# A change to a kernel

A Trainium2 kernel in raw Bass. Each change is traced through the code before it is run; then its result is given, and at the end why.

## The inputs

From the reference program:

~~~python
D_MODEL = 1024
BATCH = 1
SEQ = 1024
DEPTH = 1
DEC_BATCH = 8
DEC_SEQ = 1
PAST_LEN = 8192
PAGE_SIZE = 128
N_MEM = 256
CHUNK = 64
CONV_W = 4
EPS = 1e-6
GDN_HEADS = 8
GDN_DK = 128
GDN_DV = 128
GDN_QK = GDN_HEADS * GDN_DK
GDN_V = GDN_HEADS * GDN_DV
GDN_CONV_CH = 2 * GDN_QK + GDN_V
SSM_DINNER = 2 * D_MODEL
SSM_HEADDIM = 64
SSM_HEADS = SSM_DINNER // SSM_HEADDIM
SSM_GROUPS = 8
SSM_DSTATE = 128
SSM_BC = SSM_GROUPS * SSM_DSTATE
SSM_CONV_CH = SSM_DINNER + 2 * SSM_BC
X_HEADS = 4
X_HEADDIM = D_MODEL // X_HEADS
D_FF = 4 * D_MODEL
IN_SPLITS = (GDN_CONV_CH, GDN_V, GDN_HEADS, GDN_HEADS, SSM_DINNER, SSM_CONV_CH, SSM_HEADS, D_MODEL, D_MODEL)
IN_COLS = GDN_CONV_CH + GDN_V + 2 * GDN_HEADS + SSM_DINNER + SSM_CONV_CH + SSM_HEADS + 2 * D_MODEL
kernel_name = "hybrid_gdn_ssd_memxattn_step"
~~~

The reference program's inputs, by name, type and shape:

~~~text
x_prompt: float32 [1, 1024, 1024]
x_sample: float32 [8, 1, 1024]
mem_prompt: float32 [1, 256, 1024]
state_gdn_conv: float32 [1, 8, 3, 3072]
state_gdn: float32 [1, 8, 8, 128, 128]
state_ssm_conv: float32 [1, 8, 3, 4096]
state_ssm: float32 [1, 8, 32, 64, 128]
cache_mem_k: float32 [1, 8, 256, 4, 256]
cache_mem_v: float32 [1, 8, 256, 4, 256]
g_mix: float32 [1, 1024]
w_in: float32 [1, 1024, 12336]
gdn_conv_w: float32 [1, 4, 3072]
gdn_A_log: float32 [1, 8]
gdn_dt_bias: float32 [1, 8]
gdn_norm_w: float32 [1, 128]
w_gdn_up: float32 [1, 1024, 1024]
ssm_conv_w: float32 [1, 4, 4096]
ssm_conv_b: float32 [1, 4096]
ssm_dt_bias: float32 [1, 32]
ssm_A_log: float32 [1, 32]
ssm_D: float32 [1, 32]
ssm_norm_w: float32 [1, 2048]
w_ssm_up: float32 [1, 2048, 1024]
w_out: float32 [1, 1024, 1024]
g_mem: float32 [1, 1024]
w_mk: float32 [1, 1024, 1024]
w_mv: float32 [1, 1024, 1024]
g_x: float32 [1, 1024]
w_cq: float32 [1, 1024, 1024]
w_co: float32 [1, 1024, 1024]
g_ff: float32 [1, 1024]
w_ff_up: float32 [1, 1024, 4096]
w_ff_down: float32 [1, 4096, 1024]
g_final: float32 [1024]
~~~

## The kernel

This version passes the check below. Parts that the changes do not touch are left out, as marked.

~~~python
from contextlib import ExitStack
import concourse.bass as bass
from concourse import mybir
F32 = mybir.dt.float32
F32R = mybir.dt.float32r
ALU = mybir.AluOpType
ACT = mybir.ActivationFunctionType
AX_X = mybir.AxisListType.X
P = 128
def wait(eng, sem, value):
    if isinstance(value, int) and value <= 0:
        return
# ... lines 13 to 27 left out
    def before(self, name, it=0):
        b, n = self.place[name]
        return self.base[b] + it * self.per[b] + n
    def after(self, name, it=0):
# ... lines 32 to 53 left out
def hybrid_step(nc, io):
    x_prompt, x_sample, mem_prompt = io["x_prompt"], io["x_sample"], io["mem_prompt"]
    T, D = x_prompt.shape[1:]
    NB = x_sample.shape[0]
    NT = T + NB
    KT = D // P
    NC = T // P
# ... lines 61 to 68 left out
    SG_N = 8
    HPG = SH_N // SG_N
# ... lines 71 to 85 left out
    with ExitStack() as ctx:
        place = {}
        def sb(name, cols, rows=P):
# ... lines 89 to 103 left out
        ident = sb("ident", P)
        ones = sb("ones", P)
        triu = sb("triu", P)
        eps = sb("eps", 1)
# ... lines 108 to 137 left out
        cut = [0]
# ... lines 139 to 195 left out
        y8sq_ready, ysq_ready, yroot_ready, yrn_ready, ys_ready, bc8_ready = (
            sem(n) for n in ("y8sq_ready", "ysq_ready", "yroot_ready", "yrn_ready", "ys_ready", "bc8_ready"))
# ... lines 198 to 219 left out
        cut[0] = 0
# ... lines 221 to 243 left out
        cut[0] = XH_AT
# ... lines 245 to 247 left out
        cut[0] = 0
# ... lines 249 to 275 left out
        cut[0] = raw_at
# ... lines 277 to 283 left out
        cut[0] = 0
# ... lines 285 to 289 left out
        cut[0] = raw_at
# ... lines 291 to 293 left out
        cut[0] = 0
# ... lines 295 to 305 left out
        yo8 = [yt[:, 2 * T + q * NB:2 * T + (q + 1) * NB] for q in range(2)]
# ... lines 307 to 314 left out
        bc8 = table(2 * P)[0:NB, :]
        SST = [table(2 * P), gh[:, 0:2 * P]]
        shx, snw, ecs = table(2 * 17), table(2), table(NC * HPG)
        scw = table(4 * 29).rearrange("p (u r) -> p u r", u=4)
        ssq, srn = table(NC), table(NC)
        xdts, ysm, y8, sq8, r8, z8 = (table(2 * NB) for _ in range(6))
        assert tcut[0] <= (7 + NB) * P
        cut[0] = 0
# ... lines 323 to 343 left out
        M_N, XH_N = io["cache_mem_k"].shape[2], io["cache_mem_k"].shape[3]
# ... lines 345 to 347 left out
        cut[0] = KT * NT
# ... lines 349 to 381 left out
        wh, wl = ([wparts[:, (2 * part_ + i) * KT * P:(2 * part_ + i + 1) * KT * P] for i in range(2)]
                  for part_ in range(2))
# ... lines 384 to 391 left out
        cut[0] = KT * NT
# ... lines 393 to 413 left out
        names = ["rw", "tk0", "tk1", "s8", "tv0", "tv1",
                 "kk0", "kk1", "qk0", "qk1", "tq0", "tq1", "t8", "y0", "y1"]
# ... lines 416 to 427 left out
        names += [("od", 5), ("n8", 3), ("to0", 6), ("to1", 7)]
        gdn_plan = Banks(setup_plan.next_base(), names)
        FILL = {"rw": 8, "norm": 8, "turn": 8, "kkqk": 8, "scan": 4, "decode": 8, "level": 4}
        STEPS = ["rw", "norm", "turn", "kkqk"] + [f"level{L}" for L in range(1, 7)] \
            + [f"scan{c}" for c in range(NC)] + ["decode"]
        LAST_FILL = {"rw": 8, "norm": 6, "turn": 6, "kkqk": 4, "scan": 3, "decode": 0, "level": 0}
        def fills(step, table=FILL):
# ... lines 435 to 444 stand in the diff
        def sfills(step):
            n = lambda s: SFILL[s.rstrip("0123456789")]
            i = SSTEPS.index(step)
            return sum(n(s) for s in SSTEPS[:i]), sum(n(s) for s in SSTEPS[:i + 1])
        KV_N, MEM_T = 2 * KT, 2 * MT
        KFILL = {"cb": 12, "decode": 28, "norm": 16}
        KSTEPS = ["cb"] + [f"scan{c}" for c in range(NC)] + ["fs", "decode", "norm"]
# ... lines 452 to 454 left out
        assert kfills("norm")[1] == KV_N * KT
        mem_plan = Banks(ssm_plan.next_base(SG_N), ["xst", "xr8", "qt0", "qt1"])
# ... lines 457 to 477 left out
        W_KV = W_SSM + 6 * SG_N
# ... lines 479 to 483 left out
        A_KV = A_SSM + 18 * SG_N
# ... lines 485 to 499 left out
        SQ_F = SQ_SSM + 2 * SG_N
# ... lines 501 to 503 left out
        def cols(ap, c):
            return ap[:, c * P:(c + 1) * P]
        def half(ap, j):
            return ap[:, j * 512:(j + 1) * 512].rearrange("p (c i) -> p c i", c=4)
        def spread(col, n=P):
            return col.unsqueeze(2).broadcast_to([col.shape[0], col.shape[1], n])
        def per_chunk(mat, n):
            return mat.unsqueeze(1).broadcast_to([mat.shape[0], n, mat.shape[1]])
        SETUP_ENDS = 5
        @block.sync
        def _(sp):
# ... lines 515 to 524 left out
            for n, name in enumerate(["g_mix", "g_mem", "g_x", "g_ff"]):
# ... lines 526 to 576 left out
            def body(h, after):
                head_slab(h + 1, 1)
                wait(sp, sdec_stored, h * 16)
                sd_load(h)
                head_slab(h + 1, 2)
                wait(sp, qg_ready, h + 1)
                gb_load(h + 1)
                head_slab(h + 1, 3)
                if after:
                    head_slab(h + 2, 0)
# ... lines 587 to 641 left out
            def row_stores(g):
                sp.wait_ge(bank_taken[ssm_plan.bank("rw")], ssm_plan.after("rw", g))
# ... lines 644 to 650 left out
            def stores(g):
# ... lines 652 to 661 left out
                for q in range(2):
# ... lines 663 to 666 left out
                    sp.dma_start(tile[:, T:NT], yo8[q]).then_inc(yb_stored, 16)
# ... lines 668 to 686 left out
            def body(g, first, more, then):
                if not more:
                    sp.wait_ge(proj_full, 3 * W_KV)
                    sp.dma_start(memtok, mem_prompt[0].rearrange("(t p) c -> p t c", p=P)).then_inc(mem_loaded, 16)
                    kv_slab(1)
                row_stores(g)
                if not first:
                    stores(g - 1)
                if more:
                    ssm_slab(g + 1, 2)
                wait(sp, ssd_stored, 32 * g)
                ssd_load(g)
                if more:
                    ssm_slab(g + 1, 3)
                if not more:
                    kv_slab(2)
                csb_load(g, 3)
                if more:
                    ssm_slab(g + 1, 4)
                    ssm_slab(g + 1, 5)
                    csb_load(g + 1, 1)
                    csb_load(g + 1, 2)
                if then:
                    ssm_slab(g + 2, 0)
                elif more:
                    kv_slab(0)
                if more:
                    csb_load(g + 1, 0)
                if then:
                    ssm_slab(g + 2, 1)
# ... lines 717 to 727 left out
            sp.wait_ge(yb_stored, 64 * SG_N // 2)
# ... lines 729 to 742 left out
            sp.wait_ge(yb_stored, 64 * SG_N)
# ... lines 744 to 800 left out
            for q in range(FQ_N):
                part_ = slice(q * KT * P, (q + 1) * KT * P)
# ... lines 803 to 816 left out
        def _(pe):
            def hand(plan, name, it, mms):
                b = plan.bank(name)
                wait(pe, bank_taken[b], plan.before(name, it))
                for mm in mms(psum[:, b, :]):
                    last = mm
                last.then_inc(bank_full[b], 1)
            def taken(plan, name, it=0):
                pe.wait_ge(bank_taken[plan.bank(name)], plan.after(name, it))
# ... lines 826 to 931 left out
            def body(h, more):
                def fill(step, part=None):
                    a, z = fills(step, FILL if more else LAST_FILL)
                    if part is not None:
                        mid = (a + z) // 2
                        a, z = ((a, mid), (mid, z))[part]
                    if more:
                        qkvg(h + 1, a, z)
                    else:
                        gate_steps(a, z)
# ... lines 942 to 1080 left out
            def bcxz(g, m0, m1):
                project_parts(6 * g, W_SSM, m0, m1, lambda u, n: (proj_taken, 18 * g + (A_SSM + 3 * u + n - 2)),
                              6 * [(xh, xl)])
            bcxz(0, 24, 144)
            bT, xT0, xT1, cT = sconv
            def memory_rows():
                pe.wait_ge(memtok_scaled, MT)
                for m in range(MEM_T):
                    t, j, b = m // 2, m % 2, m % 3
                    wait(pe, memt_taken, m - 2)
                    for i in range(4):
                        mm = pe.transpose(psum[:, b, i * P:(i + 1) * P],
                                          memtok[:, t, (4 * j + i) * P:(4 * j + i + 1) * P], ident[:, :])
# ... lines 1094 to 1106 left out
            def memory_tokens():
                pe.wait_ge(proj_taken, A_UPB)
                for m in range(2 * MEM_T):
# ... lines 1110 to 1113 left out
                    for i in range(4):
                        at_k = (4 * j + i) * M_N + t * P
                        mm = pe.transpose(psum[:, m % 3, i * P:(i + 1) * P], src[:, at_k:at_k + P], ident[:, :])
# ... lines 1117 to 1141 left out
            def body(g, more):
                def fill(step):
                    if more:
                        bcxz(g + 1, *sfills(step))
                    elif step == "tx":
                        memory_rows()
                    elif step in KSTEPS:
                        keys_values(*kfills(step))
                pe.wait_ge(proj_taken, 18 * g + (A_SSM + 18))
                hand(G, "rw", g, lambda bk: (
                    pe.transpose(bk[0:11, u * P:(u + 1) * P], sraw[u][:, T:T + 11], ident[:, :]) for u in range(4)))
                fill("rw")
                pe.wait_ge(sx_ready, 4 * g + 1)
                for j in range(2):
                    hand(G, f"tb{j}", g, lambda bk, j=j: (
                        pe.transpose(cols(bk, i), cols(bT, 4 * j + i), ident[:, :]) for i in range(4)))
                fill("tb")
                pe.wait_ge(sx_ready, 4 * g + 3)
                for j in range(4):
                    hand(G, f"tx{j}", g, lambda bk, j=j: (
                        pe.transpose(cols(bk, i), cols(sconv[1 + i % 2], 2 * j + i // 2), ident[:, :])
                        for i in range(4)))
                fill("tx")
                pe.wait_ge(sx_ready, 4 * g + 4)
                hand(G, "t8", g, lambda bk: (
                    pe.transpose(bk[0:NB, i * P:(i + 1) * P], t[:, T:NT], ident[:, :]) for i, t in enumerate((bT, cT))))
# ... lines 1168 to 1171 left out
                fill("cb")
                taken(G, "tb1", g)
                taken(G, "tx3", g)
                for c in range(NC):
# ... lines 1176 to 1180 left out
                    def outputs(bk, c=c):
# ... lines 1182 to 1185 left out
                        if c:
                            taken(G, f"su{c - 1}", g)
                            yield pe.matmul(bk[:, 2 * P:4 * P], cols(cT, c), SST[c % 2], start=True, stop=True)
                    hand(G, f"y{c}", g, outputs)
                    if c == 1:
                        pe.wait_ge(z_ready, 2 * g + 2)
# ... lines 1192 to 1211 stand in the diff
                    for q in range(2)))
                if not more:
                    fill("norm")
                for p in range(4):
                    pe.wait_ge(ys_ready, NC * g + 2 * p + 2)
                    hand(G, f"to{p}", g, lambda bk, p=p: (
                        pe.transpose(cols(bk, i), yt[:, (2 * p + i % 2) * 2 * P + (i // 2) * P:][:, 0:P], ident[:, :])
                        for i in range(4)))
            body(0, True)
            with pe.Fori(1, SG_N - 1) as g:
                body(g, True)
            body(SG_N - 1, False)
# ... lines 1224 to 1228 left out
            for b in range(3, 6):
                pe.wait_ge(bank_taken[b], ssm_plan.next_base(SG_N)[b])
# ... lines 1231 to 1272 left out
            def project_all(base, before, hi, lo, ready=None, beside=()):
                for i in range(max(1, len(beside))):
                    project3(2 * i, base, lambda u, n: before(2 * i, u, n), hi, lo, ready if i == 0 else None)
                    if beside:
                        beside[i]()
                with pe.Fori(max(1, len(beside)), KT // 2) as pair:
# ... lines 1279 to 1283 left out
            project_all(W_CQ, lambda j, u, n: (sum_taken, V_CO - 2 + n) if isinstance(j, int) and j + u == 0 else
                        (proj_taken, 3 * j + (A_CQ + 3 * u + n - 2)), xBv, xlow0,
                        ready=lambda k: (xl_ready, k + 1), beside=(x_sums,))
# ... lines 1287 to 1289 left out
            for j in range(2):
                hand(G, f"qt{j}", 0, lambda bk, j=j: (
                    pe.transpose(bk[0:NB, i * P:(i + 1) * P], qT[:, (4 * j + i) * NT + T:(4 * j + i + 1) * NT],
                                 ident[:, :]) for i in range(4)))
# ... lines 1294 to 1307 left out
            for h, s in HALVES:
                pe.wait_ge(p_ready, 2 * h + s + 1)
                for t in range(MT):
                    hand(G, f"pt{t}_{h}{s}", 0, lambda bk, t=t, s=s: (
                        pe.transpose(cols(bk, c), pr[s][:, c, t * P:(t + 1) * P], ident[:, :]) for c in range(4)))
# ... lines 1313 to 1315 left out
                hand(G, f"st_{h}{s}", 0, lambda bk, s=s: (
                    pe.transpose(bk[0:XH_N, t * P:(t + 1) * P], s8[s][:, t, :], ident[:, :]) for t in range(MT)))
# ... lines 1318 to 1345 left out
            for q in range(FQ_N):
                base, v0, a0 = W_FU + 2 * KT * q, V_FU + V_Q * q, A_END + A_Q * q
                project_all(base, lambda j, u, n: (sum_taken, v0 - 2 + n) if isinstance(j, int) and j + u == 0 else
                            (proj_taken, 3 * j + (a0 + 3 * u + n - 2)), xFv, xlowv,
                            ready=(lambda k: (xl_ready, KT + k + 1)) if q == 0 else None,
                            beside=(ff_sums, ff_spread) if q == 0 else ())
# ... lines 1352 to 1361 left out
        def _(act):
# ... lines 1363 to 1366 left out
            def move(plan, name, it, dst, src, func=ACT.Copy, **kw):
                act.activation(dst, src(got(plan, name, it)), func, **kw).then_inc(bank_taken[plan.bank(name)], 1)
# ... lines 1369 to 1403 left out
            def roots_of(i):
# ... lines 1405 to 1408 left out
                if i == 2:
                    act.wait_ge(xs8_ready, 1)
                    root = act.activation(stat[0:NB, NC:NC + 1], stat[0:NB, NC:NC + 1], ACT.Sqrt, scale=1.0 / D,
                                          bias=eps[0:NB, :])
# ... lines 1413 to 1443 left out
            act.activation(rows72[64:72, :], raw72[64:72, :], ACT.Exp, scale=-1.0).then_inc(act_to_dve, 1)
# ... lines 1445 to 1479 left out
            def stores(h):
                act.wait_ge(bank_taken[G.bank("su7")], G.after("su7", h))
# ... lines 1482 to 1494 left out
            def gate_tile(pair, u, n):
                tg = (gbst if u % 2 else tgate)[u // 2]
                act.wait_ge(proj_full, 18 * pair + (3 * (W_UPA + u) + n + 1))
                act.activation(tg[:, n * GW:(n + 1) * GW], psum[:, n, 0:GW], ACT.Tanh, scale=0.5).then_inc(proj_taken, 1)
# ... lines 1499 to 1502 left out
            def body(h, first, more):
                def evac(step):
                    a, z = fills(step, FILL if more else LAST_FILL)
                    if more:
                        evacuate(h + 1, a // 8, z // 8)
                    else:
                        for m in range(a // 8, z // 8):
                            gate_tile(0, m // 3, m % 3)
# ... lines 1511 to 1514 left out
                act.wait_ge(bank_taken[G.bank("rw")], G.after("rw", h))
# ... lines 1516 to 1531 left out
                act.activation(kroot, krec, ACT.Sqrt).then_inc(kroot_ready, 1)
                act.wait_ge(dec_diff, h + 1)
                act.activation(dec1, dec1, ACT.Exp, scale=-1.0).then_inc(dec_exp, 1)
# ... lines 1535 to 1574 left out
                act.activation(oroot, osum, ACT.Sqrt).then_inc(oroot_ready, 1)
# ... lines 1576 to 1590 left out
            def gates(pair, first, last):
                def outputs_high(part_):
                    act.wait_ge(oa_stored, 16 * GH_N)
                    act.wait_ge(oa_loaded[part_], 16 * 4)
                    for k in range(4 * part_, 4 * part_ + 4):
                        act.activation(rounded(oah[:, k, :]), oraw[:, k, :], ACT.Copy).then_inc(oah_ready, 1)
                for u in range(2 if first else 0, 6):
                    for n in range(3):
# ... lines 1599 to 1607 left out
                        if first and (u, n) in ((2, 2), (3, 0)):
# ... lines 1609 to 1618 left out
            def evacuate(g, a, z):
                for m in range(a, z):
# ... lines 1621 to 1629 left out
                    else:
                        act.activation(zraw[u - 4][:, n * GW:(n + 1) * GW], psum[:, n, 0:GW], ACT.Copy, scale=0.5
                                       ).then_inc(proj_taken, 1)
            def stanh(g, u):
                if u < 4:
                    act.wait_ge(sconv_done, 4 * g + u + 1)
                    wait(act, stanh_used, 4 * g + u)
                    act.activation(stnh, sconv[u], ACT.Tanh).then_inc(stanh_ready, 1)
                else:
                    act.wait_ge(proj_taken, 18 * g + (A_SSM + 3 * u + 3))
                    if not (isinstance(g, int) and g == 0):
                        act.wait_ge(bank_full[G.bank("tz3")], G.after("tz3", g - 1))
                        act.wait_ge(yz_ready, 4 * g)
                    act.activation(zs[u - 4], zraw[u - 4], ACT.Tanh).then_inc(ztanh_ready, 1)
            for u in range(6):
# ... lines 1645 to 1647 left out
                if 0 < u < 5:
                    stanh(0, u - 1)
            stanh(0, 4)
            stanh(0, 5)
            p_out = io["p_ssm"][0, 0].rearrange("(i r) p n -> (r p) i n", r=2)
            def decays(g, q):
                act.wait_ge(csb_loaded[q % 3], 16 * g + 16 if q in (1, 2) else 32 * g + 16 * (q // 3 + 1))
                tile = mlq[q]
                for i in range(2 * HPG):
                    r, c = i // 2, 2 * q + i % 2
                    ins = act.activation(cols(tile, i), cols(tile, i), ACT.Relu, scale=-1.0,
                                         bias=shs[:, HPG * c + r:HPG * c + r + 1])
                ins.then_inc(relu_ready, 1)
                act.wait_ge(relu_ready, 4 * g + q + 1)
                act.activation(tile, tile, ACT.Exp, scale=-1.0).then_inc(sdec_exp, 1)
            def squares(g, c):
                act.wait_ge(yz_ready, 4 * g + c // 2 + 1)
                act.activation(xdd[:, 2 * P * c:2 * P * (c + 1)], yt[:, 2 * P * c:2 * P * (c + 1)], ACT.Square,
                               accum_out=ssq[:, c:c + 1]).then_inc(ysq_ready, 1)
            def memory_squares():
# ... lines 1668 to 1672 left out
                act.activation(mstat[:, :], mstat[:, :], ACT.Sqrt, scale=1.0 / D, bias=eps[:, :]).then_inc(mroot_ready, 1)
                act.wait_ge(mrn_ready, 1)
                for t in range(MT):
                    act.activation(memtok[:, t, :], memtok[:, t, :], ACT.Copy, scale=mrn[:, t:t + 1]
                                   ).then_inc(memtok_scaled, 1)
            def memory_rows():
                for m in range(MEM_T):
                    t, j, b = m // 2, m % 2, m % 3
                    act.wait_ge(memt_full, m + 1)
                    for i in range(4):
                        k = 4 * j + i
                        ins = act.activation(mn[:, k, t * P:(t + 1) * P], psum[:, b, i * P:(i + 1) * P], ACT.Copy,
                                             scale=vt[:, v_mem + k:v_mem + k + 1])
# ... lines 1686 to 1699 left out
            def body(g, first, more, then):
                def evac(step):
                    if more:
                        a, z = sfills(step)
                        evacuate(g + 1, a // 8, z // 8)
                    elif step in KSTEPS:
                        a, z = kfills(step)
                        keys_values(a // KT, z // KT)
                wait(act, srw_stored, 96 * g)
                wait(act, stf_stored, 32 * g)
                move(G, "rw", g, srw[0:11, :], lambda bk: bk[0:11, :])
                evac("rw")
                for j in range(2):
                    move(G, f"tb{j}", g, half(btok, j), lambda bk: bk.rearrange("p (c i) -> p c i", c=4))
                if not more:
                    memory_squares()
# ... lines 1716 to 1721 stand in the diff
                act.activation(ecs, shs[:, 0:NC * HPG], ACT.Exp).then_inc(ecs_ready, 1)
                decays(g, 1)
                evac("tx")
                if more:
                    high_weights((6 * g, W_SSM + 8))
# ... lines 1727 to 1733 stand in the diff
                        decays(g, 3)
                    if more and c in (2, 4, 6):
                        stanh(g + 1, c // 2 - 1)
                    if c >= 2:
# ... lines 1738 to 1766 stand in the diff
            with act.Fori(1, SG_N - 2) as g:
                body(g, False, True, True)
            body(SG_N - 2, False, True, False)
            body(SG_N - 1, False, False, False)
            for s_ in (ssd_stored, stf_stored):
                act.wait_ge(s_, 32 * SG_N)
            act.wait_ge(yb_stored, 64 * SG_N)
            act.wait_ge(srw_stored, 96 * SG_N)
# ... lines 1775 to 1777 left out
            def residual_tile(k, v0, accs, acc, sq, hi, gain):
# ... lines 1779 to 1781 left out
                if hi is not None:
                    act.activation(rounded(hi[:, k, :]), x1v[:, k, :], ACT.Copy, scale=vt[:, gain + k:gain + k + 1]
# ... lines 1784 to 1813 left out
            move(G, "xst", 0, xstat, lambda bk: bk[:, 0:9], ACT.Sqrt, scale=1.0 / D, bias=eps[:, :])
# ... lines 1815 to 1825 left out
            for j in range(2):
                move(G, f"qt{j}", 0, qtok[0:NB, j * 512:(j + 1) * 512], lambda bk: bk[0:NB, :])
            G = attn_plan
            def weights(h, s):
                act.wait_ge(mx_ready, 2 * h + s + 1)
                for i in range(2):
                    bk = got(G, f"sc{i}_{h}{s}")
                    for c in range(2):
                        n = 2 * i + c
                        ins = act.activation(pr[s][:, n, :], bk[:, c * M_N:(c + 1) * M_N], ACT.Exp,
                                             scale=xsc[:, 4 * s + n:4 * s + n + 1], bias=nmx[s][:, n:n + 1],
# ... lines 1837 to 1839 left out
                for i in range(2):
                    move(G, f"qb{i}_{h}{s}", 0, qrep[s][:, i * 512:(i + 1) * 512], lambda bk: bk)
            weights(0, 0)
            weights(0, 1)
            for h, s in HALVES:
                for t in range(MT):
                    move(G, f"pt{t}_{h}{s}", 0, PT[:, t, :], lambda bk: bk)
# ... lines 1847 to 1849 left out
                move(G, f"st_{h}{s}", 0, e4[s][0:XH_N, :], lambda bk: bk[0:XH_N, 0:M_N], ACT.Exp,
                     scale=x_scale, bias=mx4[s][0:XH_N, :], accum_out=sm4[s][0:XH_N, :])
                for k in range(2):
                    part_ = (2 * h + k) * NT + s * 512
                    act.activation(rounded(atB[:, part_:part_ + 512]), got(G, f"o{k}_{h}{s}"), ACT.Copy
                                   ).then_inc(ohi_ready, 1)
                move(G, f"pb_{h}{s}", 0, pT8[s], lambda bk: bk[:, 0:MT * XH_N])
# ... lines 1857 to 1868 left out
            for j in range(4):
                relu(j, 0)
                if j == 1:
                    move(G, "fst", 0, xstat, lambda bk: bk[:, 0:9], ACT.Sqrt, scale=1.0 / D, bias=eps[:, :])
# ... lines 1873 to 1888 left out
        def _(dve):
# ... lines 1890 to 1896 left out
            def taken(plan, name, it=0):
                dve.wait_ge(bank_taken[plan.bank(name)], plan.after(name, it))
            def do(ins):
                lane.step(ins)
                lane.settle()
# ... lines 1902 to 2007 left out
            def mix(h, u):
                dve.wait_ge(tanh_ready, 4 * h + u + 1)
                src, dst = (conv[u], conv[u]) if u < 3 else (ggr, ggs)
                out_ready, n = (qkv_ready, 3 * h + u + 1) if u < 3 else (gate_ready, h + 1)
                dve.scalar_tensor_tensor(out=dst, in0=tnh[u % 2 if u < 3 else 1], scalar=1.0, in1=src,
                                         op0=ALU.add, op1=ALU.mult).then_inc(out_ready, 1)
                dve.wait_ge(out_ready, n)
                dve.sem_inc(tanh_used, 1)
# ... lines 2016 to 2031 left out
            def body(h, more):
                def beside(step):
                    for m in BESIDE.get(step, ()) if more else ():
                        if isinstance(m, str):
                            mix(h + 1, int(m[-1]))
                        else:
                            if m == (0, 0):
                                dve.wait_ge(cw_ready, h + 2)
                            convolve(h + 1, *m)
# ... lines 2041 to 2056 left out
                dve.reciprocal(krec, krec).then_inc(krec_ready, 1)
# ... lines 2058 to 2089 left out
                give(G, "t8", dve.tensor_copy(k8[0:NB, :], got(G, "t8", h)[0:NB, 0:P]))
# ... lines 2091 to 2111 left out
                for S in range(1, 4):
# ... lines 2113 to 2116 left out
                    beside(f"level{2 * S - 1}")
                    beside(f"level{2 * S}")
                for c in range(NC):
# ... lines 2120 to 2132 left out
                    beside(f"scan{c}")
# ... lines 2134 to 2141 left out
                do(dve.reciprocal(orec, oroot))
# ... lines 2143 to 2145 left out
                taken(G, "n8", h)
                do(dve.reciprocal(ro8, ro8))
# ... lines 2148 to 2152 left out
                for j in range(2):
                    bk = got(G, f"to{j}", h)
# ... lines 2155 to 2157 left out
                    give(G, f"to{j}", ins)
                for j in range(2):
                    taken(G, f"to{j}", h)
                dve.sem_inc(oa_ready, 1)
                beside("end")
# ... lines 2163 to 2172 left out
            def gated(pair, i, first):
                if not first:
# ... lines 2175 to 2195 left out
            def conv_columns(g):
# ... lines 2197 to 2199 left out
                dve.tensor_copy(scw[:, 3:4, :], ctv[:, bass.ds(g + (GT_N + nx + SG_N), 1), :])
# ... lines 2201 to 2205 left out
            def mix(g, u):
                if u < 4:
                    dve.wait_ge(stanh_ready, 4 * g + u + 1)
                    dve.scalar_tensor_tensor(out=sconv[u], in0=stnh, scalar=1.0, in1=sconv[u],
                                             op0=ALU.add, op1=ALU.mult).then_inc(sx_ready, 1)
                    dve.wait_ge(sx_ready, 4 * g + u + 1)
                    dve.sem_inc(stanh_used, 1)
                else:
                    dve.wait_ge(ztanh_ready, 2 * g + u - 3)
                    dve.scalar_tensor_tensor(out=zs[u - 4], in0=zs[u - 4], scalar=1.0, in1=zraw[u - 4],
                                             op0=ALU.add, op1=ALU.mult).then_inc(z_ready, 1)
            conv_columns(0)
            dve.wait_ge(scw_ready, 1)
            for u in range(4):
                for i in range(CW):
                    convolve(0, u, i)
                mix(0, u)
# ... lines 2223 to 2230 stand in the diff
                            mix(g + 1, int(m[-1]))
                        else:
                            if m == (0, 0):
                                dve.wait_ge(scw_ready, g + 2)
                            convolve(g + 1, *m)
                lane.restart()
                wait(dve, ssd_ready, g)
                wait(dve, sdec_exp, 4 * g)
                dve.tensor_copy(shs, sh[:, bass.ds(g * 4 * NC * HPG, 4 * NC * HPG)]).then_inc(shs_ready, 1)
# ... lines 2240 to 2245 stand in the diff
                                    for i in range(4))
                skip = dcol[:, bass.ds(g * HPG, HPG)].unsqueeze(1).broadcast_to([P, 2, HPG]).unsqueeze(3).broadcast_to(
                    [P, 2, HPG, HD])
                def by_pair(t, j):
                    return t[:, 512 * j:512 * (j + 1)].rearrange("p (c r e) -> p c r e", c=2, r=HPG)
                for j in range(4):
                    bk = got(G, f"tx{j}", g).rearrange("p (c r e) -> p c r e", c=2, r=HPG)
                    for t, dst in ((dt, xdt), (dtd, xdd)):
                        dve.tensor_tensor(by_pair(dst, j), bk,
                                          t[:, 2 * j:2 * j + 2, :].unsqueeze(3).broadcast_to([P, 2, HPG, HD]), ALU.mult)
                dve.wait_ge(shx_ready, g + 1)
                for q in range(2):
                    dve.tensor_scalar(y8[:, q * NB:(q + 1) * NB], sconv[1 + q][:, T:NT], shx[:, 17 * q + 16:17 * q + 17],
# ... lines 2259 to 2262 left out
                if not more:
                    dve.wait_ge(mroot_ready, 1)
                    dve.reciprocal(mrn[:, :], mstat[:, :]).then_inc(mrn_ready, 1)
                dve.wait_ge(x_used, g + 1)
                mix(g, 4)
                mix(g, 5)
# ... lines 2269 to 2276 left out
                give(G, "t8", dve.tensor_copy(bc8, got(G, "t8", g)[0:NB, 0:2 * P]))
                taken(G, "t8", g)
# ... lines 2279 to 2282 left out
                taken(G, "cb0", g)
                taken(G, "cb1", g)
                def weights(q):
# ... lines 2286 to 2289 left out
                    beside(f"weights{q}")
# ... lines 2291 to 2296 left out
                for c in range(NC):
                    bk = got(G, f"su{c}", g)
                    new = SST[(c + 1) % 2]
                    if c == 0:
                        ins = dve.tensor_copy(new, bk[:, 0:2 * P])
                    else:
                        taken(G, f"su{c - 1}", g)
                        do(dve.tensor_tensor(new.rearrange("p (r e) -> p r e", r=HPG),
                                             SST[c % 2].rearrange("p (r e) -> p r e", r=HPG),
# ... lines 2306 to 2329 left out
                    beside(f"scan{c}")
# ... lines 2331 to 2337 left out
                for j in range(2):
                    bk = got(G, f"bb{j}", g).rearrange("p (b n) -> p b n", b=4)
                    for q in range(2):
                        part = ssd[:, (q * NB + 4 * j) * P:(q * NB + 4 * j + 4) * P]
                        last_read(f"bb{j}", q, dve.tensor_tensor(
# ... lines 2343 to 2348 stand in the diff
                        part = ssd[:, (q * NB + 4 * j) * P:(q * NB + 4 * j + 4) * P]
                        last_read(f"cc{j}", q, dve.tensor_tensor(stmp, part, bk, ALU.mult))
                        do(dve.tensor_reduce(ysm[:, q * NB + 4 * j:q * NB + 4 * j + 4],
                                             stmp.rearrange("p (b n) -> p b n", b=4), AX_X, ALU.add))
# ... lines 2353 to 2380 stand in the diff
            def low_part(lo, raw, hi, ready, count, done):
                dve.wait_ge(ready, count)
                dve.tensor_tensor(rounded(lo), raw, hi, ALU.subtract).then_inc(done, 1)
            def mixed(j, i):
                first = isinstance(j, int) and j == 0
                for n in range(3):
                    if first:
# ... lines 2388 to 2393 left out
                    bank = n + 3 * i if first else n
# ... lines 2395 to 2446 left out
            dve.reciprocal(xrn, xstat).then_inc(xrn_ready, 1)
# ... lines 2448 to 2460 left out
            def masked_query(h, s):
                dve.tensor_tensor(qm[s][0:NB, :], qtok[0:NB, :],
                                  ident[0:NB, h * 2 + s:h * 2 + s + 1].broadcast_to([NB, D]), ALU.mult
# ... lines 2464 to 2470 left out
            def shares(h, s):
                taken(G, f"sc1_{h}{s}")
                dve.reciprocal(prs[s], psm[s]).then_inc(rs_ready, 1)
# ... lines 2474 to 2498 left out
            def low_output(h, s):
                for k in range(2):
                    bk = got(G, f"o{k}_{h}{s}")
                    dve.wait_ge(ohi_ready, 4 * h + 2 * s + k + 1)
                    part_ = slice((2 * h + k) * NT + s * 512, (2 * h + k) * NT + s * 512 + 512)
# ... lines 2504 to 2537 left out
            dve.reciprocal(xrn, xstat).then_inc(xrn_ready, 1)
# ... lines 2539 to 2587 left out
        def _(pool):
            lane = Lane(pool, pool_step)
            def do(ins):
                lane.step(ins)
                lane.settle()
# ... lines 2593 to 2597 left out
            pool.affine_select(out=ident[:, :], in_=ones[:, :], pattern=[[-1, P]], compare_op=ALU.is_equal,
                                  fill=0.0, base=0, channel_multiplier=1).then_inc(ident_ready, 1)
# ... lines 2600 to 2604 left out
            do(pool.affine_select(out=triu[:, :], in_=ones[:, :], pattern=[[1, P]], compare_op=ALU.is_ge,
                                  fill=0.0, base=0, channel_multiplier=-1))
            b8 = bd8[:, :].rearrange("p (b e) -> p b e", b=NB)
            do(pool.affine_select(out=b8, in_=b8, pattern=[[-1, NB], [0, P]], compare_op=ALU.is_equal,
                                  fill=0.0, base=0, channel_multiplier=1))
            ex = expand[0:32, :].rearrange("p (h e) -> p h e", h=SH_N)
            do(pool.affine_select(out=ex, in_=ex, pattern=[[-1, SH_N], [0, HD]], compare_op=ALU.is_equal,
                                  fill=0.0, base=0, channel_multiplier=1))
            do(pool.memset(lvl[:, :], 0.0))
            for L in range(7):
# ... lines 2615 to 2618 left out
                do(pool.affine_select(out=m, in_=m, pattern=[[-2 * b, nblk], [0, b]], compare_op=ALU.is_ge,
                                      fill=0.0, base=-b, channel_multiplier=1))
                do(pool.affine_select(out=m, in_=m, pattern=[[2 * b, nblk], [0, b]], compare_op=ALU.is_ge,
                                      fill=0.0, base=2 * b - 1, channel_multiplier=-1))
# ... lines 2623 to 2634 left out
            def body(h, more):
                lane.restart()
                low_weights((4 * h, 5))
                for i, d in enumerate((dec1, dec2)):
                    pool.wait_ge(dec_exp, 2 * h + i + 1)
                    waited()
                    dv = d.rearrange("p (c i) -> p c i", c=NC)
                    pool.affine_select(out=dv, in_=dv, pattern=[[0, NC], [-1, P] if i == 0 else [1, P]],
                                       compare_op=ALU.is_gt if i == 0 else ALU.is_ge, fill=0.0, base=0,
                                       channel_multiplier=1 if i == 0 else -1).then_inc(dec_masked, 1)
                for j in range(2):
                    pool.wait_ge(bank_taken[G.bank(f"kk{j}")], G.after(f"kk{j}", h))
                for S in range(4):
                    if S == 2:
                        pool.wait_ge(bank_full[G.bank("y1")], G.after("y1", h))
                        pool.wait_ge(x0_ready, 2 * h + 2)
                    elif S > 2:
                        pool.wait_ge(bank_full[G.bank("p1_1")], G.after("p1_1", h))
                    waited()
                    pool.tensor_tensor(
                        aml[S % 2].rearrange("p (c i) -> p c i", c=NC), amat.rearrange("p (c i) -> p c i", c=NC),
                        per_chunk(cols(lvl, S), NC), ALU.mult).then_inc(am_ready, 1)
                    if more and S in (2, 3):
                        low_weights((4 * h, 4 + S))
                    elif S == 3:
                        low_weights((4 * h, 6))
                pool.wait_ge(hs_ready, h + 1)
                pool.wait_ge(sdec_loaded, 16 * h + 16)
                sdv = sdec.rearrange("p (b e) -> p b e", b=NB)
                pool.tensor_tensor(sdv, sdv, spread(hs8[:, 0:NB]), ALU.mult).then_inc(sd_ready, 1)
                if more:
                    low_weights((4 * h, 8))
# ... lines 2667 to 2683 left out
            def body(g, more, then):
                lane.restart()
                for index in range(7, 11):
                    if more:
                        low_weights((6 * g, W_SSM + index))
                pool.wait_ge(shx_ready, g + 1)
                pool.wait_ge(ssd_loaded, 32 * g + 32)
                for q in range(2):
                    sv = ssd[:, q * NB * P:(q + 1) * NB * P].rearrange("p (b n) -> p b n", b=NB)
                    ins = pool.tensor_tensor(sv, sv, spread(shx[:, 17 * q + NB:17 * q + 2 * NB]), ALU.mult)
                ins.then_inc(ssd_ready, 1)
                for index in range(11, 12 + then):
                    if more:
                        low_weights((6 * g, W_SSM + index))
# ... lines 2698 to 2784 left out
~~~

## The check

Each version is built for the chip and then run in the instruction-level simulator with its race detector on. The run must end, and the outputs must be finite and agree with the reference within bounds. A version can fail by a data race, a semaphore race, a deadlock, NaN or inf, wrong values, a read of memory that it has not written, or a refusal by the build. The simulator fills memory that was never written with NaN and refuses most reads of bytes that still belong to an earlier tile.

## Change 1, to the kernel above

~~~diff
--- before.py
+++ after.py
@@ -435,10 +435,11 @@
             n = lambda s: table[s.rstrip("0123456789")]
             i = STEPS.index(step)
             return sum(n(s) for s in STEPS[:i]), sum(n(s) for s in STEPS[:i + 1])
-        snames = ["rw"] + ["tb0", "tb1", "tx0", "tx1", "tx2", "tx3", "t8", "cb0", "cb1"]
+        snames = [("rw", 7)] + ["tb0", "tb1", "tx0", "tx1", "tx2", "tx3", "t8", "cb0", "cb1"]
         for c in range(NC):
             snames += [(f"su{c}", 5 + c % 2), (f"y{c}", 3 + c % 2)] + ([(f"tz{c // 2}", 7)] if c % 2 else [])
-        snames += [("fs", 7), "bb0", "bb1", "cc0", "cc1", "n8", "to0", "to1", "to2", "to3"]
+        snames += [("fs", 7)] + [(f"{n}{j}", 3 + 2 * i + j) for i, n in enumerate(("bb", "cc")) for j in range(2)] \
+            + [("n8", 7)] + [(f"to{p}", 3 + p) for p in range(4)]
         ssm_plan = Banks(gdn_plan.next_base(GH_N), snames)
         SFILL = {"rw": 8, "tb": 8, "tx": 16, "cb": 24, "scan": 8, "fs": 8, "decode": 0, "norm": 16}
         SSTEPS = ["rw", "tb", "tx", "cb"] + [f"scan{c}" for c in range(NC)] + ["fs", "decode", "norm"]
@@ -1192,20 +1193,31 @@
                     if c % 2:
                         hand(G, f"tz{c // 2}", g, lambda bk, c=c: (
                             pe.transpose(cols(bk, i), cols(zs[i % 2], c - 1 + i // 2), ident[:, :]) for i in range(4)))
-                    fill(f"scan{c}")
-                taken(G, "su7", g)
-                hand(G, "fs", g, lambda bk: (
-                    pe.transpose(bk[:, i * P:(i + 1) * P], cols(SST[0], i), ident[:, :]) for i in range(2)))
-                fill("fs")
+                    if c < NC - 1:
+                        fill(f"scan{c}")
+                def spread_rows(part_, j):
+                    hand(G, f"{('bb', 'cc')[part_]}{j}", g, lambda bk: (
+                        pe.matmul(cols(bk, i), ident[0:NB, 4 * j + i:4 * j + i + 1].broadcast_to([NB, P]),
+                                  bc8[:, part_ * P:(part_ + 1) * P], start=True, stop=True) for i in range(4)))
+                def final_state():
+                    taken(G, "su7", g)
+                    hand(G, "fs", g, lambda bk: (
+                        pe.transpose(bk[:, i * P:(i + 1) * P], cols(SST[0], i), ident[:, :]) for i in range(2)))
                 pe.wait_ge(bc8_ready, g + 1)
-                for part_, name in enumerate(("bb", "cc")):
-                    for j in range(2):
-                        hand(G, f"{name}{j}", g, lambda bk, j=j, part_=part_: (
-                            pe.matmul(cols(bk, i), ident[0:NB, 4 * j + i:4 * j + i + 1].broadcast_to([NB, P]),
-                                      bc8[:, part_ * P:(part_ + 1) * P], start=True, stop=True) for i in range(4)))
-                fill("decode")
                 if more:
+                    first = sfills(f"scan{NC - 1}")[0]
+                    for i in range(4):
+                        spread_rows(i // 2, i % 2)
+                        bcxz(g + 1, first + 4 * i, first + 4 * i + 4)
+                    final_state()
                     fill("norm")
+                else:
+                    fill(f"scan{NC - 1}")
+                    final_state()
+                    fill("fs")
+                    for i in range(4):
+                        spread_rows(i // 2, i % 2)
+                    fill("decode")
                 pe.wait_ge(y8sq_ready, g + 1)
                 hand(G, "n8", g, lambda bk: (
                     pe.matmul(bk[:, 0:NB], ones[:, :], sq8[:, q * NB:(q + 1) * NB], start=(q == 0), stop=(q == 1))
@@ -1716,6 +1728,8 @@
                     memory_rows()
                 act.wait_ge(shs_ready, g + 1)
                 decays(g, 0)
+                if not first:
+                    stanh(g, 3)
                 evac("tb")
                 if more:
                     high_weights((6 * g, W_SSM + 7))
@@ -1727,7 +1741,8 @@
                 decays(g, 2)
                 evac("cb")
                 for c in range(NC):
-                    evac(f"scan{c}")
+                    if c < NC - 1:
+                        evac(f"scan{c}")
                     if more and c in (0, 2, 5):
                         high_weights((6 * g, W_SSM + (9, 10, 11)[c // 2]))
                     if c == 2:
@@ -1738,29 +1753,31 @@
                         squares(g, c - 2)
                 for c in range(NC - 2, NC):
                     squares(g, c)
+                act.wait_ge(ysq_ready, NC * g + NC)
+                act.activation(ssq, ssq, ACT.Sqrt, scale=1.0 / (2 * P), bias=eps[:, :]).then_inc(yroot_ready, 1)
+                evac(f"scan{NC - 1}")
+                if more:
+                    evac("fs")
                 act.wait_ge(srw_stored, 96 * g + 96)
                 move(G, "fs", g, stf, lambda bk: bk[:, 0:2 * P])
                 act.wait_ge(bank_taken[G.bank("fs")], G.after("fs", g))
                 for q in range(2):
                     act.dma_start(p_out[:, bass.ds(2 * g + q, 1)].rearrange("p o n -> p (o n)"), cols(stf, q)
                                   ).then_inc(stf_stored, 16)
-                evac("fs")
+                if not more:
+                    evac("fs")
                 if then:
                     high_weights((6 * g, W_SSM + 12))
-                if more:
-                    stanh(g + 1, 3)
-                act.wait_ge(ysq_ready, NC * g + NC)
-                act.activation(ssq, ssq, ACT.Sqrt, scale=1.0 / (2 * P), bias=eps[:, :]).then_inc(yroot_ready, 1)
-                evac("decode")
-                move(G, "n8", g, r8[:, 0:NB], lambda bk: bk[:, 0:NB], ACT.Sqrt, scale=1.0 / (2 * P), bias=eps[:, :])
                 act.wait_ge(yrn_ready, g + 1)
                 for c in range(NC):
                     part_ = yt[:, 2 * P * c:2 * P * (c + 1)]
                     act.activation(part_, part_, ACT.Copy, scale=srn[:, c:c + 1]).then_inc(ys_ready, 1)
+                evac("decode")
+                move(G, "n8", g, r8[:, 0:NB], lambda bk: bk[:, 0:NB], ACT.Sqrt, scale=1.0 / (2 * P), bias=eps[:, :])
                 evac("norm")
                 if more:
-                    stanh(g + 1, 4)
-                    stanh(g + 1, 5)
+                    for u in range(4, 6):
+                        stanh(g + 1, u)
                 else:
                     memory_tokens()
             body(0, True, True, True)
@@ -2223,8 +2240,8 @@
             BESIDE_S = {"weights0": [(0, 0)], "weights1": [(0, 1)], "weights2": [(0, 2), (0, 3)],
                         "scan0": [(1, 0)], "scan1": [(1, 1)], "scan2": [(1, 2)],
                         "scan3": [(1, 3), "mix0"], "scan4": [(2, 0)], "scan5": [(2, 1), (2, 2), "mix1"],
-                        "scan6": [(2, 3)], "scan7": [(3, 0), (3, 1), (3, 2), (3, 3), "mix2"], "end": ["mix3"]}
-            def body(g, more):
+                        "scan6": [(2, 3)], "norm": ["mix2", (3, 0)], "end": [(3, 1), (3, 2), (3, 3)]}
+            def body(g, first, more):
                 def beside(step):
                     for m in BESIDE_S.get(step, ()) if more else ():
                         if isinstance(m, str):
@@ -2240,6 +2257,8 @@
                 dve.wait_ge(shs_ready, g + 1)
                 do(dve.tensor_copy(snw, vt[:, bass.ds(2 * g + v_ssm, 2)]))
                 dve.tensor_copy(shx, dtx[:, bass.ds(g * 34, 34)]).then_inc(shx_ready, 1)
+                if not first:
+                    mix(g, 3)
                 if more:
                     conv_columns(g + 1)
                 cs, dt, dtd, dch = (shs[:, i * NC * HPG:(i + 1) * NC * HPG].rearrange("p (c r) -> p c r", c=NC)
@@ -2343,6 +2362,8 @@
                             stmp.rearrange("p (b n) -> p b n", b=4), bk,
                             spread(xdts[:, q * NB + 4 * j:q * NB + 4 * j + 4]), ALU.mult))
                         do(dve.tensor_tensor(part, part, stmp, ALU.add))
+                dve.wait_ge(yroot_ready, g + 1)
+                dve.reciprocal(srn, ssq).then_inc(yrn_ready, 1)
                 for j in range(2):
                     bk = got(G, f"cc{j}", g)
                     for q in range(2):
@@ -2353,28 +2374,28 @@
                 do(dve.tensor_tensor(y8, y8, ysm, ALU.add))
                 do(dve.tensor_tensor(y8, y8, z8, ALU.mult))
                 dve.tensor_tensor(sq8, y8, y8, ALU.mult).then_inc(y8sq_ready, 1)
-                dve.wait_ge(yroot_ready, g + 1)
-                dve.reciprocal(srn, ssq).then_inc(yrn_ready, 1)
-                beside("end")
-                taken(G, "n8", g)
-                do(dve.reciprocal(r8[:, NB:2 * NB], r8[:, 0:NB]))
-                dve.wait_ge(ysq_ready, NC * g + NC)
-                for q in range(2):
-                    dve.scalar_tensor_tensor(out=yo8[q], in0=y8[:, q * NB:(q + 1) * NB], scalar=snw[:, q:q + 1],
-                                             in1=r8[:, NB:2 * NB], op0=ALU.mult, op1=ALU.mult)
+                beside("norm")
                 for p in range(4):
                     bk = got(G, f"to{p}", g)
                     for q in range(2):
                         ins = dve.tensor_scalar(yt[:, 512 * p + 2 * P * q:512 * p + 2 * P * (q + 1)], bk[:, 2 * P * q:2 * P * (q + 1)],
                                                 snw[:, q:q + 1], None, ALU.mult)
                     give(G, f"to{p}", ins)
+                taken(G, "n8", g)
+                do(dve.reciprocal(r8[:, NB:2 * NB], r8[:, 0:NB]))
+                dve.wait_ge(ysq_ready, NC * g + NC)
+                for q in range(2):
+                    ins = dve.scalar_tensor_tensor(out=yo8[q], in0=y8[:, q * NB:(q + 1) * NB], scalar=snw[:, q:q + 1],
+                                                   in1=r8[:, NB:2 * NB], op0=ALU.mult, op1=ALU.mult)
+                do(ins)
                 for p in range(4):
                     taken(G, f"to{p}", g)
                 dve.sem_inc(yb_ready, 1)
-            body(0, True)
+                beside("end")
+            body(0, True, True)
             with dve.Fori(1, SG_N - 1) as g:
-                body(g, True)
-            body(SG_N - 1, False)
+                body(g, False, True)
+            body(SG_N - 1, False, False)
             dve.drain().then_inc(phase_done, 1)
             dve.wait_ge(phase_done, 20)
             lane.restart()
~~~

### Trace

1. The hunks, in order.
   - Plan: `("rw", 7)`. bb0/bb1/cc0/cc1 go to banks 3/4/5/6, n8 to 7, to0..to3 to 3..6.
   - PE: for `more`, the 16 projection steps of scan7 and fs are cut into four fours between bb/cc hands, and fs comes after them.
   - ACT: `stanh(g, 3)` moves into the next body. The ssq root goes before the scan7 evacuation, and the `ys_ready` scaling before n8.
   - DVE: mix2 and convolve (3,0) move to "norm", (3,1..3) to "end", and mix 3 to the next body. The `srn` reciprocal moves between bb and cc, and the to copies precede n8 and yo8.

2. Plan. `hand` waits `plan.before`, so each bank's list order must equal PE's issue order.
   - Bank 3: y0, y2, y4, y6, bb0, to0.
   - Bank 4: y1..y7, bb1, to1.
   - Bank 5: su0..su6, cc0, to2.
   - Bank 6: su1..su7, cc1, to3.
   - Bank 7: rw, perhaps one of tb..cb, tz0..tz3, fs, n8.
   
   PE issues y7, tz3, bb0, bb1, cc0, cc1, fs, n8, to0..to3, and every bank agrees. In the last body fs precedes bb0, but no bank is shared between them. The rule for unpinned names is left out. Whichever bank cb0 has, `taken(G, "cb0", g)` stands before DVE's weights, so an su0 on the same bank is released early.

3. Projection counts. SFILL sums to 8+8+16+24+64+8+0+16 = 144, or 18 tiles of 8. scan7 starts at 56+56 = 112. The four calls cover 112-116, 116-120, 120-124 and 124-128, and `fill("norm")` covers 128-144. "decode" is zero. ACT evacuates tile 14 for scan7, 15 for fs, and 16 and 17 for norm. Does a break inside an accumulation harm it? The intervening matmuls write banks 3-6, while projections use 0-2. The Trainium skill's PSUM page gives `first_mm` a zero region of one bank by quadrants, so the open sum keeps its bits. The body of `project_parts` is left out; KFILL's `"cb": 12` is also not a multiple of 8. Nothing is missed or repeated.

4. Can the end of a `more` body block? Take g=0.
   - PE needs bank 3 taken after y6, bank 4 after y7, 5 after su6 and 6 after su7. All are given in DVE's scan loop, before DVE waits for `yroot_ready`.
   - ACT does squares 6 and 7, which need `yz_ready` 4 from the scan, then the root, then tiles 14 and 15.
   - Tile 14 needs bb0 and bb1 handed; tile 15 needs cc0 and cc1 handed. Neither hand waits for DVE's decode work.
   - DVE reads bb, finds `yroot_ready` 1, raises `yrn_ready`, reads cc and raises `y8sq_ready`.
   - ACT takes fs, scales the eight chunks, then takes n8. PE's n8 needs fs taken and y8sq, both already reachable.
   
   No edge returns to an unfinished instruction.

5. Last body. PE runs fill scan7, fs, fill fs, bb/cc, fill decode, n8. ACT runs evac scan7, move fs, evac fs, then `yrn_ready`, scaling, evac decode, n8. Could ACT wait for yrn while PE waits for evacuation before bb? The evacuations PE needs up to bb0 are no later than scan7 and fs, and both precede ACT's yrn wait. The 28 decode steps come after all of bb and cc, so DVE can deliver yrn. That closes.

6. The stanh/mix chain for group 1.
   - Body 0 does stanh(1,0..2) at c=2, 4, 6. stanh(1,2) waits `sconv_done` 7, from (2,3) beside scan6, and `stanh_used` 6, from mix1 at scan5.
   - DVE's mix2 at "norm" waits `stanh_ready` 7, then raises `sx_ready` to 7 and `stanh_used` to 7.
   - Convolve (3,3) at "end" should bring `sconv_done` to 8.
   - Body 1: ACT's `stanh(1, 3)` waits `sconv_done` 8 and `stanh_used` 7. DVE's `mix(1, 3)` waits `stanh_ready` 8 and gives `sx_ready` 8.
   
   Group 0's u=3 is handled in both prologues, and `first` skips it. At g=7, ACT `body(SG_N - 1, False, ...)` and DVE `body(SG_N - 1, False, False)` both run it. Numbers match on the first, middle and last trip.

7. Does the moved mix wait in a circle? ACT reaches stanh(g,3) after rw, tb0, tb1 and decays(g,0). tb hands need `sx_ready` 4g+1, met by mix0. decays needs `shs_ready`, raised before the mix, and csb_load(g,0), issued in SP's previous body. The inside of that load is left out; its printed place is after work of body g-1 only. PE's tx needs 4g+3, supplied by mix2, and t8 needs 4g+4. `mix(g, 3)` precedes DVE's tx reads, and ACT needs none of those to reach stanh. No cycle among printed lines.

8. sconv[3] is cT, read by PE in t8, cb and the y hands. Convolve (3,0) of g+1 overwrites it at "norm", after DVE has got cc1, issued behind y7. The Trainium skill says matmuls start and complete in program order, so cc1's increment implies y7's reads ended. sconv[2] is read by tx only after 4g+3, so the later mix2 is covered. scw is replaced by `conv_columns(g + 1)` on the same DVE queue, after the "end" convolutions and mix 3's waits. stnh has one buffer, guarded by `stanh_used`.

9. The to copies now come before the `ysq_ready` wait. Could DVE overwrite yt while ACT's squares or scaling read it? Each to hand waits `ys_ready` NC*g+2p+2. ACT raises that after scaling, which follows yrn; yrn follows yroot, which waits `ysq_ready` NC*g+NC. The pair p transposed is the pair overwritten, and `got` orders the write after the read. The removed cover is thus supplied transitively.

10. yo8 and the store. Formerly the to gives came after yo8 and ordered it before `yb_ready`. Now `do(ins)` settles the second yo8 write before the `taken` waits and the `sem_inc`. The first precedes it on VectorE's strict FIFO. r8's reciprocal has its own `do` and follows `taken(G, "n8", g)`. srn is written once per group, after the previous group's scaling reached DVE through its to hands. ssq's in-place root waits for all eight accumulations.

11. fs reads SST[0] later than before. The next write to SST[0] is at c=1 of body g+1, behind su1, which PE issues after fs. bc8 is rewritten only after t8 of g+1, behind cc1. zraw[1], written by tile 15, was consumed by mix(g,5) before the scan.

12. No printed wait is short. The riskiest new access is DVE's early overwrite of yt, closed by `pe.wait_ge(ys_ready, NC * g + 2 * p + 2)`. What remains is the unprinted insides of `convolve`, `evacuate`, `Lane` and `Banks`. The forecast is a pass.

Verdict before the run: it passes the check (chance of passing: 77 in 100).

### Result

The version deadlocked.

~~~text
DeadlockException: Deadlock detected!
simulate(): machine quiescent with 50 timeline(s) still parked — deadlock:
  core 0 I-14164: parked on SemWait { wait: SyncWait { sync_type: semaphore, id: 238, ant_name: Some("mrn_ready"), wait_mode: sem_ge_imm, wait_value: Some(1), wait_reg: None }, receive_overhead_ns: 8 }
  core 0 I-17042: parked on SemWait { wait: SyncWait { sync_type: semaphore, id: 202, ant_name: Some("stanh_ready"), wait_mode: sem_ge_imm, wait_value: Some(32), wait_reg: None }, receive_overhead_ns: 7 }
[cut]
~~~

## Trying a fix

The uncut part of the message shows two parked waits. `stanh_ready` at 32 is VectorE's `mix(g, 3)` for g=7, since 4*7+3+1 is 32. `mrn_ready` at 1 is ScalarE's wait in `memory_squares()`. In the last body ScalarE calls `memory_squares()` before the added `stanh(g, 3)`, while VectorE runs the added `mix(g, 3)` before the tx reads and the `mrn` reciprocal. Each waits for the other. The two added calls set it off; step 7 overlooked the memory branch. The tanh must precede that branch, since its `sconv_done` 32 comes from the previous body. Moving it leaves VectorE's order alone. The squares' scratch is left out and likely could share `stnh`, so they also wait for `stanh_used` 32. No other printed place shows the slip.

~~~diff
--- before.py
+++ after.py
@@ -1724,11 +1724,12 @@
                 for j in range(2):
                     move(G, f"tb{j}", g, half(btok, j), lambda bk: bk.rearrange("p (c i) -> p c i", c=4))
+                if not first:
+                    stanh(g, 3)
                 if not more:
+                    act.wait_ge(stanh_used, 4 * g + 4)
                     memory_squares()
                     memory_rows()
                 act.wait_ge(shs_ready, g + 1)
                 decays(g, 0)
-                if not first:
-                    stanh(g, 3)
                 evac("tb")
                 if more:
~~~

ScalarE now raises `stanh_ready` to 32 before it needs `mrn_ready`. VectorE can then finish mix 3, read tx and form the reciprocal. The added wait needs only that mix, whose inputs come from body 6 and this tanh, so it makes no new circle. The counts on all trips stay the same. The remaining risk is a fault hidden by the deadlock: an overlap in left-out buffers or a race in the reordered tail. Chance of passing: 80 in 100.

The patched version passed the check.

The run confirms that the tanh ahead of the memory branch ends the deadlock; the patched version was not run on a chip. "The tanh must precede that branch" is too strong: `mix(g, 3)` could instead follow the `mrn` reciprocal. The `stanh_used` wait rests on a guess at left-out scratch, was not tested alone, and adds order that the cycle does not need.

## Why change 1 failed

ScalarE and VectorE each run their own stream in order, and a wait holds back what that engine issues after it. In the kernel before the change, ACT's `stanh(g + 1, 3)` and DVE's "end" `mix3` both ran in the preceding body, so neither stood in this chain.

A chip would hang too: these are the program's own semaphore waits, and the Trainium skill's hang-debugging page names unsatisfiable waits as a cause.

The trace in hindsight. Step 7 went wrong: "ACT reaches stanh(g,3) after rw, tb0, tb1 and decays(g,0)". Apart from `evac("rw")`, which it also leaves out, that list holds for bodies 1 to 6 only. For g = 7 it omits the printed `if not more: memory_squares()` and `memory_rows()`, which stand a few lines above the moved call. Its "No cycle among printed lines" is therefore false. So is its "ACT needs none of those to reach stanh" for g = 7. Step 12 is wrong for the same reason in leaving only "the unprinted insides" open.

All the pieces were printed: looking up `memory_squares`, and following its wait to DVE's `if not more:` block below the moved mix, closes the loop.

Step 6's arithmetic is right, but its "Numbers match on the first, middle and last trip" checked only counts, not what precedes each wait in the last body. Step 5 did single out the last body, yet began at scan7 and never walked its opening.

Step 10 also leans on queue order for completion of the first yo8 write. Strict FIFO alone does not prove that point, but `do(ins)` waits for the second yo8 write, which the first precedes on the same queue, and that covers the first; the patched version keeps those lines unchanged and passed.

To carry over. When a producer or its waiting consumer moves in a loop body that has special cases, walk both engines' streams for each flag combination. Check that no wait ahead of the producer depends on work behind the consumer's wait.
